# A change to a kernel

A Trainium2 kernel in Tile. Each change is traced through the code before it is run; then its result is given, and at the end why.

## The inputs

From the reference program:

~~~python
D_MODEL = 1024
BATCH = 1
SEQ = 256
DEPTH = 1
MEM_LEN = 256
MLA_NOPE = 128
MLA_ROPE = 64
MLA_V = 128
MLA_HEADS = D_MODEL // MLA_V
MLA_KV_RANK = 256
GLA_HEADS = 4
GLA_DK = D_MODEL // 2 // GLA_HEADS
GLA_DV = D_MODEL // GLA_HEADS
GLA_GATE_RANK = 16
GLA_GATE_NORMALIZER = 16.0
GLA_CHUNK = 64
MEM_HEADS = 4
MEM_DQK = 64
MEM_DV = D_MODEL // MEM_HEADS
N_BRANCHES = 3
D_FF = 4 * D_MODEL
ATTN_BLOCK = 128
ROPE_THETA = 10000.0
EPS = 1e-6
IN_SPLITS = (
    MLA_HEADS * (MLA_NOPE + MLA_ROPE),
    MLA_KV_RANK,
    MLA_ROPE,
    GLA_HEADS * GLA_DK,
    GLA_HEADS * GLA_DK,
    GLA_HEADS * GLA_DV,
    GLA_GATE_RANK,
    GLA_HEADS * GLA_DV,
    MEM_HEADS * MEM_DQK,
    N_BRANCHES * D_MODEL,
)
D_IN = sum(IN_SPLITS)
GRID_W = 64
CTX_LEN = 256
HEAD_DIM = 64
A_HEADS = 8
A_KV_HEADS = 2
A_GROUPS = A_HEADS // A_KV_HEADS
B_HEADS = 8
B_KV_HEADS = 2
B_GROUPS = B_HEADS // B_KV_HEADS
WINDOW = 128
BLOCK = 128
D_FF_2 = 2816
CONV_WIDTH = 3
LN_EPS = 1e-5
N_MOD = 6
def setup_inputs(seed=0):
    out = dict(first_inputs(seed))
    for name, value in second_inputs(seed + 1).items():
        if name != "x":
            out[name + "_2"] = value
    return out
def setup_inputs(seed=0):
    import zlib
    import numpy as np
    out = dict(_drawn_inputs(seed))
    spreads = {}
    factors = {'g_mix': 4.041,
     'b_gate': 8.0,
     'g_ckv': 8.0,
     'g_q_nope': 8.0,
     'g_k_nope': 8.0,
     'g_q_rope': 8.0,
     'g_k_rope': 8.0,
     'b_gla_gate': 8.0,
     'g_gla_out': 8.0,
     'g_mem': 8.0,
     'g_q_mem': 8.0,
     'g_k_mem': 8.0,
     'g_ffn': 3.334,
     'ctx_2': 8.0,
     'c_ctx_2': 6.141,
     'b_mod_2': 5.738,
     'b_in_2': 8.0,
     'attn_sink_2': 8.0,
     'q_norm_g_2': 8.0,
     'k_norm_g_2': 8.0,
     'w_branch_b_2': 2.958,
     'ln1_b_2': 2.876,
     'conv_b_2': 8.0,
     'ln2_b_2': 2.85}
    for name, (base, spread) in spreads.items():
        noise = np.random.default_rng([zlib.crc32(name.encode()), seed]).standard_normal(out[name].shape)
        drawn = base * np.exp(spread * noise) if base else spread * noise
        out[name] = jnp.asarray(drawn.astype(out[name].dtype))
    for name, factor in factors.items():
        out[name] = (out[name] * factor).astype(out[name].dtype)
    return out
~~~

## The kernel

This version passes the check below. Parts that the changes do not touch are left out, as marked.

~~~python
from contextlib import ExitStack
import numpy as np
import concourse.bass as bass
import concourse.tile as tile
from concourse import mybir
from concourse._compat import with_exitstack
F32 = mybir.dt.float32
F32R = mybir.dt.float32r
BF16 = mybir.dt.bfloat16
I32 = mybir.dt.int32
U8 = mybir.dt.uint8
AF = mybir.ActivationFunctionType
# ... lines 13 to 24 left out
HALF = 1024
# ... lines 26 to 40 left out
class Line:
    def __init__(self, gen, t):
        self.gen, self.t, self.done = gen, t, False
class Order:
    def __init__(self, nc):
        self.e = {"PE": 0.0, "A": 0.0, "V": 0.0, "G": 0.0}
        self.cur = Line(None, 0.0)
        self.lines = []
        self.raw = {"A": nc.scalar, "V": nc.vector, "G": nc.gpsimd}
    def charge(self, eng, us):
        start = max(self.e[eng], self.cur.t)
        self.e[eng] = self.cur.t = start + us
    def spawn(self, gen, t=None):
        line = Line(gen, self.e["PE"] if t is None else t)
        self.lines.append(line)
        return line
    def advance(self, line):
        prev, self.cur = self.cur, line
# ... lines 59 to 63 left out
        self.cur = prev
    def poll(self):
        while True:
            now = self.e["PE"]
            line = next((x for x in self.lines if x.t <= now), None)
            if line is None:
                return
            self.advance(line)
    def step(self):
        if not self.lines:
            return False
        line = min(self.lines, key=lambda x: x.t)
        self.e["PE"] = max(self.e["PE"], line.t)
        self.advance(line)
        return True
class Engine:
    def __init__(self, order, name):
        self.order, self.name, self.eng = order, name, order.raw[name]
    def __getattr__(self, op):
        f = getattr(self.eng, op)
        name, order = self.name, self.order
        def call(*args, **kw):
            o = kw.get("out", args[0] if args else None)
# ... lines 87 to 89 left out
            if op in ("reduce_max", "reduce_sum", "bn_stats"):
                src = kw.get("in_", args[1] if len(args) > 1 else o)
                n = 1
                for w in src.shape[1:]:
                    n *= w
            if name == "A":
                us = 0.2 + 0.00085 * n + (0.1 if kw.get("accum_out") is not None else 0)
            elif name == "V":
                us = 0.15 + 0.00106 * n
            elif kw.get("op") == ALU.pow:
# ... lines 100 to 108 left out
@with_exitstack
def kernel_body(ctx: ExitStack, tc: tile.TileContext, d, out):
    nc = tc.nc
    SY = nc.sync
    od = Order(nc)
    V, A, G = Engine(od, "V"), Engine(od, "A"), Engine(od, "G")
    const = ctx.enter_context(tc.tile_pool(name="const", bufs=1))
    wp = ctx.enter_context(tc.tile_pool(name="wp", bufs=3))
    big = ctx.enter_context(tc.tile_pool(name="big", bufs=8))
    midp = ctx.enter_context(tc.tile_pool(name="midp", bufs=8))
    t5p = ctx.enter_context(tc.tile_pool(name="t5p", bufs=15))
    tmp = ctx.enter_context(tc.tile_pool(name="tmp", bufs=24))
    psp = ctx.enter_context(tc.tile_pool(name="psp", bufs=1, space=PSUM))
    uid = [0]
    def nm(s):
        uid[0] += 1
        return f"{s}_{uid[0]}"
    banks = [psp.tile([128, 512], F32, tag=f"ps{i}", name=f"ps{i}") for i in range(8)]
    bank_free = {i: 0.0 for i in range(8)}
    bank_of = {}
    def bank():
        if not bank_free:
            return None
        i = min(bank_free, key=bank_free.get)
        t = bank_free.pop(i)
        od.cur.t = max(od.cur.t, t)
        bank_of[id(banks[i])] = i
        return banks[i]
    def free(*bs):
        for b in bs:
            bank_free[bank_of.pop(id(b))] = od.cur.t
    def n_free():
        return sum(t <= od.e["PE"] + 0.2 for t in bank_free.values())
    def until(cond):
        while not cond():
            od.cur.t = max(od.cur.t, od.e["PE"]) + 0.2
            yield
    def sm(w, name="s"):
        if w > 32:
            return t5p.tile([128, 512], F32, tag="C", name=nm(name))[:, :w]
        return tmp.tile([128, 32], F32, tag="s", name=nm(name))[:, :w]
    def t5(dt=F32, name="t5"):
        return t5p.tile([128, 512], dt, tag="C", name=nm(name))
    def mid(dt=F32, name="mid"):
        return midp.tile([128, 1024], dt, tag="B", name=nm(name))
    def bigt(dt=F32, name="big"):
        return big.tile([128, 2048], dt, tag="A", name=nm(name))
    def two(t):
        return t.rearrange("p (t v) -> p t v", t=2)
    def k_t(t):
        return t.rearrange("p (k t) -> p k t", t=T)
    def act3():
        return k_t(bigt(F32R, "ah")), k_t(bigt(F32R, "al"))
    def tok(t):
        return slice(t * 128, (t + 1) * 128)
    def mm(o, lhsT, rhs, start, stop):
        nc.tensor.matmul(o, lhsT=lhsT, rhs=rhs, start=start, stop=stop)
        n = 1
        for w in rhs.shape[1:]:
            n *= w
        if rhs.dtype == F32R:
            us = 0.00042 * n
        elif rhs.dtype == BF16:
            us = 0.00045 * n
        else:
            us = max(0.11, 0.00168 * n) * {32: 0.27, 64: 0.53}.get(lhsT.shape[-1], 1.0)
        od.charge("PE", us)
    def mm3(o, lh, ll, rh, rl, start, stop):
        mm(o, lh, rh, start, False)
        mm(o, lh, rl, False, False)
        mm(o, ll, rh, False, stop)
    def tp(o, src):
        nc.tensor.transpose(o, src, ident)
        od.charge("PE", 0.109)
    chunks = []
    st = {}
    def sub_engine(t):
        if st.get("calm") or max(od.e["V"], t) + 1.2 <= max(od.e["G"], t) + 2.7:
            return V
        return G
# ... lines 189 to 194 stand in the diff
                src, n = chunks[c][:2]
                raw = wp.tile([128, 2 * HALF], F32, tag="raw", name=nm("raw"))
                SY.dma_start(out=raw[:, :2 * n], in_=src)
# ... lines 198 to 203 stand in the diff
                n = chunks[c][1]
                raw, t = self.raws[c]
                src = raw[:, i * n:(i + 1) * n]
                th, tl, bufs = ("rawm", "macc", 2) if st.get("spare") and self.n_split % 5 > 2 else ("wh", "wl", 3)
# ... lines 208 to 215 stand in the diff
                    V.tensor_copy(h[:, :n], src)
                sub_engine(od.cur.t).tensor_tensor(
                    out=l[:, :n], in0=src, in1=h[:, :n].bitcast(F32), op=ALU.subtract)
                self.split[self.n_split] = (h[:, :n], l[:, :n], od.cur.t)
                od.cur = prev
                if i == 1:
                    self.raws.pop(c)
                self.n_split += 1
                self.dma((self.n_split // 2) + 3)
# ... lines 225 to 231 stand in the diff
        def take(self, n):
            i = self.n_next
            self.ahead(i + n)
            self.n_next += n
            return [self.split.pop(i + k) for k in range(n)]
    ws = Stream()
    lines = {}
    def track(key, line):
        lines.setdefault(key, []).append(line)
    def u_fm(x, post, key=None, nk=KT, quantum=2):
        while n_free() < 1:
            yield "wait"
        xh, xl = st[x]
        ps = bank()
        for c in range(2):
            h, l = ws.next()
            wh, wl = (a.rearrange("p (k c) -> p k c", k=nk) for a in (h, l))
            o = ps[:, c * 256:(c + 1) * 256]
            for k in range(nk):
                mm3(o, wh[:, k, :], wl[:, k, :], xh[:, k, :], xl[:, k, :], k == 0, k == nk - 1)
                if k % quantum == quantum - 1:
                    yield
        track(key, od.spawn(post(ps)))
    def u_tm(nh, n, x, post, key=None, nk=KT):
        while n_free() < 2:
            yield "wait"
        xh, xl = st[x]
        ps = [bank(), bank()]
        per = nk // nh
        for i in range(nh):
            h, l = ws.next()
            wh, wl = (a.rearrange("p (k c) -> p k c", k=per) for a in (h, l))
            for t in range(2):
                for k in range(per):
                    kk = i * per + k
                    o = ps[t][:, :n]
                    mm(o, xh[:, kk, tok(t)], wh[:, k, :], kk == 0, False)
                    mm(o, xh[:, kk, tok(t)], wl[:, k, :], False, False)
                    mm(o, xl[:, kk, tok(t)], wh[:, k, :], False, kk == nk - 1)
                    yield
                if i == nh - 1:
                    track(key, od.spawn(post(ps[t], t)))
    def u_out(ks, nk, xs):
        if ks[0] == 0:
            while n_free() < 4:
                yield "wait"
            st["po"] = [bank() for _ in range(4)]
        ps = st["po"]
        for k in ks:
            h, l = ws.next()
            xh, xl = xs(k)
            for t in range(2):
                for c in range(2):
                    o = ps[t * 2 + c]
                    cc = slice(c * 512, (c + 1) * 512)
                    mm(o, xh[:, tok(t)], h[:, cc], k == 0, False)
                    mm(o, xh[:, tok(t)], l[:, cc], False, False)
                    mm(o, xl[:, tok(t)], h[:, cc], False, k == nk - 1)
                    yield
    def u_out_last(ks, nk, xs, post, key):
        ps = st["po"]
        hs = ws.take(len(ks))
        for t in range(2):
            for i, k in enumerate(ks):
                h, l, ready_t = hs[i]
                xh, xl = xs(k)
                od.cur.t = max(od.cur.t, ready_t)
                for c in range(2):
                    o = ps[t * 2 + c]
                    cc = slice(c * 512, (c + 1) * 512)
                    mm(o, xh[:, tok(t)], h[:, cc], k == 0, False)
                    mm(o, xh[:, tok(t)], l[:, cc], False, False)
                    mm(o, xl[:, tok(t)], h[:, cc], False, k == nk - 1)
                    yield
                if t == 1:
                    ws.ahead(ws.n_next + i + 1)
            track(key, od.spawn(post(t, ps)))
    def u_tm_first(n, x, post, key):
        while n_free() < 2:
            yield "wait"
        xh, xl = st[x]
        ps = [bank(), bank()]
        hs = ws.take(3)
        per = KT // 4
        for t, first in ((0, True), (1, True), (0, False), (1, False)):
            while not (x, t) in st:
                yield "wait"
            if t == 0 and not first:
                hs = [ws.next() + (0.0,)]
            for i, (h, l, ready_t) in enumerate(hs):
                od.cur.t = max(od.cur.t, ready_t)
                wh, wl = (a.rearrange("p (k c) -> p k c", k=per) for a in (h, l))
                for k in range(per):
                    kk = (i if first else 3) * per + k
                    o = ps[t][:, :n]
                    mm(o, xh[:, kk, tok(t)], wh[:, k, :], kk == 0, False)
                    mm(o, xh[:, kk, tok(t)], wl[:, k, :], False, False)
                    mm(o, xl[:, kk, tok(t)], wh[:, k, :], False, kk == KT - 1)
                    yield
                if t == 1 and first:
                    ws.ahead(ws.n_next + i + 1)
            if not first:
                track(key, od.spawn(post(ps[t], t)))
    def need(*lines):
        while not all(x.done for x in lines):
            yield "wait"
    def run(main):
        line = Line(main, 0.0)
        while True:
            od.cur = line
            line.t = 0.0
            try:
                r = next(line.gen)
            except StopIteration:
# ... lines 346 to 351 stand in the diff
        while od.step():
            pass
    vec = const.tile([128, NVEC], F32, name="vec")
    row = const.tile([128, NROW], F32, name="row")
    cst = const.tile([128, NCST], F32, name="cst")
    lmask = const.tile([128, 8, 128], U8, name="lmask")
    def vc(name, i=0, n=1):
        a = VEC[name][0] + i
        return vec[:, a:a + n]
    def rw(name):
        return row[:, ROW[name][0]:ROW[name][1]]
    def cs(name):
        return cst[:, CST[name][0]:CST[name][1]]
    ident = cs("ident")
    neghalf = const.tile([128, 16], F32, name="neghalf")
    one = const.tile([128, 1], F32, name="one")
    identb = const.tile([128, 128], BF16, name="identb")
    maskb = const.tile([128, 3, 128], BF16, name="maskb")
    def rstd_of(ss, n, eps, scale):
        v = sm(n, "rv")
        G.tensor_scalar(out=v, in0=ss, scalar1=scale, scalar2=eps, op0=ALU.mult, op1=ALU.add)
        r = sm(n, "rr")
        G.tensor_tensor(out=r, in0=v, in1=neghalf[:, :n], op=ALU.pow)
        return r
    def split_act(src, hi, lo):
        A.copy(hi, src)
        V.tensor_tensor(out=lo, in0=src, in1=hi.bitcast(F32), op=ALU.subtract)
    def bc(ap, n):
        return ap.unsqueeze(2).to_broadcast([128, ap.shape[1], n])
    def heads(ap, w=64):
        return ap.rearrange("p (n w) -> p n w", w=w)
    def rms_rows(src, g_row, dst):
        ss = sm(1, "ss")
        A.activation(out=dst, in_=src, func=AF.Square, accum_out=ss)
        yield
        r = rstd_of(ss, 1, EPS, 1.0 / D)
        yield
        V.scalar_tensor_tensor(out=dst, in0=src, scalar=r, in1=g_row, op0=ALU.mult, op1=ALU.mult)
        yield
    def tm_to_fm(s, t, xh, xl, scale=None, bias=None, nk=KT):
        for k0 in range(0, nk, 4):
            m = min(4, nk - k0)
            yield from until(lambda: n_free() >= 1)
            ps = bank()
            for k in range(m):
                tp(ps[:, k * 128:(k + 1) * 128], s[:, (k0 + k) * 128:(k0 + k + 1) * 128])
            yield
            pv = ps[:, :m * 128].rearrange("p (k t) -> p k t", k=m)
            hi, lo = xh[:, k0:k0 + m, tok(t)], xl[:, k0:k0 + m, tok(t)]
            if scale is None:
                split_act(pv, hi, lo)
            else:
                fv = t5(name="tf")[:, :m * 128].rearrange("p (k t) -> p k t", k=m)
                for k in range(m):
                    A.activation(out=hi[:, k, :], in_=pv[:, k, :], func=AF.Identity, scale=scale(k0 + k),
                                 bias=bias(k0 + k) if bias else 0.0)
                    V.tensor_scalar(out=fv[:, k, :], in0=pv[:, k, :], scalar1=scale(k0 + k),
                                    scalar2=bias(k0 + k) if bias else 0.0, op0=ALU.mult, op1=ALU.add)
                V.tensor_tensor(out=lo, in0=fv, in1=hi.bitcast(F32), op=ALU.subtract)
            free(ps)
            yield
    def rope(src, n, ctab, stab, half, dst):
        w = n * 64
        a, b = sm(w if w > 32 else 64, "ra"), sm(w if w > 32 else 64, "rb")
        E2 = G if n > 2 else V
        V.tensor_tensor(out=heads(a), in0=heads(src), in1=ctab.unsqueeze(1).to_broadcast([128, n, 64]), op=ALU.mult)
        E2.tensor_tensor(out=heads(b), in0=heads(src), in1=stab.unsqueeze(1).to_broadcast([128, n, 64]), op=ALU.mult)
        yield
        def v(x):
            return x.rearrange("p (m two f) -> p m two f", two=2, f=half)
        av, bv, ov = v(a), v(b), v(dst)
        V.tensor_tensor(out=ov[:, :, 0, :], in0=av[:, :, 0, :], in1=bv[:, :, 1, :], op=ALU.subtract)
        V.tensor_tensor(out=ov[:, :, 1, :], in0=av[:, :, 1, :], in1=bv[:, :, 0, :], op=ALU.add)
        yield
    def head_rms(src, n, w, dst):
        sq = sm(n * w, "sq")
        A.activation(out=sq, in_=src, func=AF.Square)
        yield
        ss = sm(n, "hs")
        V.reduce_sum(ss, heads(sq, w), axis=AX.X)
# ... lines 432 to 434 left out
        V.tensor_tensor(out=heads(dst, w), in0=heads(src, w), in1=bc(r, w), op=ALU.mult)
    def to_T(src, dst, t, scale=None):
        n = src.shape[1] // 128
        yield from until(lambda: n_free() >= 1)
        pt = bank()
        for i in range(n):
            tp(pt[:, i * 128:(i + 1) * 128], src[:, i * 128:(i + 1) * 128])
        yield
        pv = pt[:, :n * 128].rearrange("p (i t) -> p i t", i=n)
        if scale is None:
# ... lines 445 to 458 left out
    def prologue():
# ... lines 460 to 467 left out
        G.memset(neghalf, -0.5)
        G.memset(one, 1.0)
# ... lines 470 to 476 left out
    def rope_tables():
# ... lines 478 to 486 left out
            V.tensor_scalar(out=ang[:, t, :], in0=cs("inv"), scalar1=pos[:, t:t + 1], scalar2=None, op0=ALU.mult)
        kk_ = const.tile([128, 2, 32], F32, name="kk_")
        V.tensor_scalar(out=kk_, in0=ang, scalar1=float(1.0 / (2 * np.pi)), scalar2=None, op0=ALU.mult)
        V.tensor_scalar(out=kk_, in0=kk_, scalar1=12582912.0, scalar2=None, op0=ALU.add)
        V.tensor_scalar(out=kk_, in0=kk_, scalar1=-12582912.0, scalar2=None, op0=ALU.add)
        for cc in (C1, C2, C3):
            V.scalar_tensor_tensor(out=ang, in0=kk_, scalar=-cc, in1=ang, op0=ALU.mult, op1=ALU.add)
        V.tensor_scalar(out=ang, in0=ang, scalar1=3.141592, scalar2=-3.141592, op0=ALU.min, op1=ALU.max)
        yield
        sin1 = const.tile([128, 2, 32], F32, name="sin1")
        cos1 = const.tile([128, 2, 32], F32, name="cos1")
        A.activation(out=sin1, in_=ang, func=AF.Sin)
        A.activation(out=cos1, in_=ang, func=AF.Sin, scale=0.5)
        yield
        V.tensor_tensor(out=cos1, in0=cos1, in1=cos1, op=ALU.mult)
        V.tensor_scalar(out=cos1, in0=cos1, scalar1=-2.0, scalar2=1.0, op0=ALU.mult, op1=ALU.add)
        for which, tb in (("c", cos1), ("s", sin1)):
            for q, g in (("q", "gq_rope"), ("k", "gk_rope")):
                o = const.tile([128, 2, 64], F32, name=f"tab_{q}_{which}")
                for hf in range(2):
                    V.tensor_tensor(out=o[:, :, hf * 32:(hf + 1) * 32], in0=tb,
                                    in1=rw(g)[:, hf * 32:(hf + 1) * 32].unsqueeze(1).to_broadcast([128, 2, 32]),
                                    op=ALU.mult)
                tabs[q, which] = o
        ax = cs("ax").rearrange("p (w t f) -> p w t f", w=2, t=2)
        for i, which in enumerate(("c", "s")):
            tabs["a", which] = ax[:, i]
            for q, g in (("q2", "qn2"), ("k2", "kn2")):
                o = const.tile([128, 2, 64], F32, name=f"tab_{q}_{which}")
                V.tensor_tensor(out=o, in0=ax[:, i], in1=rw(g).unsqueeze(1).to_broadcast([128, 2, 64]), op=ALU.mult)
                tabs[q, which] = o
        bgh = const.tile([128, 24], F32, name="bgh")
        V.tensor_scalar(out=bgh, in0=vc("b_gate", 0, 24), scalar1=0.5, scalar2=None, op0=ALU.mult)
        bg2 = const.tile([128, 16], F32, name="bg2")
        V.tensor_scalar(out=bg2, in0=vc("b_g2", 0, 16), scalar1=0.5, scalar2=None, op0=ALU.mult)
        ggh = const.tile([128, 2], F32, name="ggh")
        V.tensor_scalar(out=ggh, in0=vc("g_gla", 0, 2), scalar1=0.5, scalar2=None, op0=ALU.mult)
        st["bgh"], st["bg2"], st["ggh"] = bgh, bg2, ggh
        cT = const.tile([128, 8, 2], F32, name="cT")
        G.memset(ones, 1.0)
        for i, name in enumerate(("c", "cc")):
            th = sm(8, "cth")
            A.activation(out=th, in_=vc(name, 0, 8), func=AF.Tanh, scale=0.5)
            V.scalar_tensor_tensor(out=th, in0=th, scalar=1.0, in1=vc(name, 0, 8), op0=ALU.add, op1=ALU.mult)
            V.tensor_scalar(out=cT[:, :, i], in0=th, scalar1=0.5, scalar2=None, op0=ALU.mult)
        st["cv"] = cT
    mod = const.tile([128, 48, 2], F32, name="mod")
    ones = const.tile([128, 128], F32, name="ones")
    def mod_worker():
        steps = [(m, k) for m in MOD_ORDER for k in range(8)]
        raws, at = {}, {}
        def load(i):
            if i < len(steps):
                m, k = steps[i]
                raws[i] = wp.tile([128, 1024], F32, tag="rawm", name=nm("rawm"), bufs=2)
                at[i] = max(od.cur.t, od.e["A"]) + 4.0
                nc.scalar.dma_start(out=raws[i], in_=d["w_mod"][m, k])
        load(0)
        od.cur.t += 4.0
        yield
        for i, (m, k) in enumerate(steps):
            load(i + 1)
            yield from until(lambda: od.cur.t >= at[i])
            yield from until(lambda: od.e["V"] <= od.e["PE"] + (0.2 if m not in st["urgent"] else 2.0))
            if k == 0:
                if m == 2:
                    yield from until(lambda: "ffn1" in st)
                back = i // 8 - (1 if m < 2 or MOD_ORDER[i // 8 - 1] < 2 else 2)
                if back >= 0:
                    yield from until(lambda: ready(("mod", MOD_ORDER[back])))
                accs = [wp.tile([128, 1024], F32, tag="macc", name=nm("macc"), bufs=2) for _ in range(2 if m < 2 else 1)]
            src = raws.pop(i)
            for v, acc in enumerate(accs):
                c = st["cv"][:, k, v:v + 1]
                if k == 0:
                    V.tensor_scalar(out=acc, in0=src, scalar1=c, scalar2=None, op0=ALU.mult)
                else:
                    V.scalar_tensor_tensor(out=acc, in0=src, scalar=c, in1=acc, op0=ALU.mult, op1=ALU.add)
            od.cur.t = max(od.cur.t, od.e["PE"]) + 1.0
            yield
            if k == 7:
                track(("mod", m), od.spawn(mod_post(m, accs), max(od.cur.t, od.e["V"]) + MODP))
        yield from until(lambda: ready(*(("mod", m) for m in range(6))))
        st["spare"] = True
    def mod_post(m, accs):
        if m in (2, 5):
            if "gate_r" not in st:
                st["gate_r"] = two(bigt(name="gate_r"))
            gb = mid(name="gb")
            nc.gpsimd.dma_start(out=gb, in_=d["b_mod_rows"][m // 3])
            for g in range(2):
                yield from until(lambda: n_free() >= 1)
                cc = slice(g * 512, (g + 1) * 512)
                pg = bank()
                mm(pg, ones, accs[0][:, cc], True, True)
                yield
                V.tensor_tensor(out=st["gate_r"][:, m // 3, cc], in0=pg, in1=gb[:, cc], op=ALU.add)
                free(pg)
            return
        yield from until(lambda: n_free() >= 1)
        ps = bank()
        n = 0
        for acc in accs:
            for g in range(2):
                mm(ps[32 * n:32 * n + 32, :], ones[:, 0:32], acc[:, g * 512:(g + 1) * 512], True, True)
                n += 1
        yield
        rows = t5(name="mrow")
        A.copy(rows[:32 * n], ps[:32 * n])
        free(ps)
        yield
        yield from until(lambda: n_free() >= 1)
        pt = bank()
        for i in range(4):
            nc.tensor.transpose(pt[:, i * 128:i * 128 + 32 * n], rows[:32 * n, i * 128:(i + 1) * 128], ident[:32 * n, :32 * n])
            od.charge("PE", 0.109)
        yield
        for v in range(len(accs)):
            for g in range(2):
                f = m * 8 + g * 4
                src = pt.rearrange("p (i q r) -> p i q r", i=4, q=4)[:, :, 2 * v + g, 0]
                V.tensor_tensor(out=mod[:, f:f + 4, v], in0=src, in1=vc("b_mod", f, 4), op=ALU.add)
        free(pt)
        if m in (1, 4):
            V.tensor_scalar(out=mod[:, m * 8:m * 8 + 8, :len(accs)], in0=mod[:, m * 8:m * 8 + 8, :len(accs)],
                            scalar1=1.0, scalar2=None, op0=ALU.add)
        if m == 4:
            sc2 = const.tile([128, 8], F32, name="sc2")
            V.tensor_tensor(out=sc2, in0=vc("ln1_g", 0, 8), in1=mod[:, 32:40, 0], op=ALU.mult)
            sh2 = const.tile([128, 8], F32, name="sh2")
            V.tensor_tensor(out=sh2, in0=vc("ln1_b", 0, 8), in1=mod[:, 32:40, 0], op=ALU.mult)
            V.tensor_tensor(out=sh2, in0=sh2, in1=mod[:, 24:32, 0], op=ALU.add)
            st["sc2"], st["sh2"] = sc2, sh2
    def p_odd(ps, t):
        if t == 0:
            st["kz"] = k_t(t5(name="kz"))
            G.memset(st["kz"], 0.0)
            st["ck"] = (k_t(t5(F32R, "ckh")), k_t(t5(F32R, "ckl")))
            st["aT"] = t5(name="aT")[:, :T]
            G.memset(st["aT"], 0.0)
        od_ = sm(336, "odd")
        A.copy(od_, ps[:, :336])
        free(ps)
        ss = sm(2, "oss")
        junk = sm(256, "oj")
        A.activation(out=junk, in_=od_[:, 0:256], func=AF.Square, accum_out=ss[:, 0:1])
        A.activation(out=junk[:, :64], in_=od_[:, 256:320], func=AF.Square, scale=2.0, accum_out=ss[:, 1:2])
        yield
        r = rstd_of(ss, 2, EPS, 1.0 / 256)
        yield
        cn = sm(256, "cn")
        V.tensor_scalar(out=cn, in0=od_[:, 0:256], scalar1=r[:, 0:1], scalar2=None, op0=ALU.mult)
        V.tensor_scalar(out=od_[:, 256:320], in0=od_[:, 256:320], scalar1=r[:, 1:2], scalar2=None, op0=ALU.mult)
        yield
        yield from tm_to_fm(cn, t, st["ck"][0], st["ck"][1], scale=lambda k: vc("g_ckv", k), nk=2)
        kd = sm(192, "kd")
        yield from rope(od_[:, 256:320], 1, tabs["k", "c"][:, t, :], tabs["k", "s"][:, t, :], 32, kd[:, 0:64])
        V.tensor_copy(kd[:, 64:128], kd[:, 0:64])
        V.memset(kd[:, 128:160], 1.0)
        V.tensor_copy(kd[:, 128:144], od_[:, 320:336])
        yield
        yield from until(lambda: n_free() >= 1)
        pt = bank()
        tp(pt[:, 0:128], kd[:, 0:128])
        tp(pt[0:32, 128:256], kd[:, 128:160])
        yield
        A.copy(st["kz"][0:64, 0, tok(t)], pt[0:64, 0:128])
# ... lines 654 to 695 left out
    def p_sr(g):
        def post(ps, t):
            th = t5(name="th")
            A.activation(out=th, in_=ps, func=AF.Tanh, scale=0.5)
            yield
            V.scalar_tensor_tensor(out=st["sr"][:, t, g * 512:(g + 1) * 512], in0=th, scalar=1.0, in1=ps,
# ... lines 702 to 710 left out
    def softmax(views, groups, scale, outs):
# ... lines 712 to 717 left out
        V.tensor_scalar(out=nmx, in0=mx, scalar1=-scale, scalar2=None, op0=ALU.mult)
# ... lines 719 to 728 left out
        for p, g in zip(outs, groups):
            for i in range(g):
                G.tensor_scalar(out=p[:, i, :], in0=p[:, i, :], scalar1=rc[:, o:o + 1], scalar2=1.0,
# ... lines 732 to 834 left out
    def c_gla(h):
# ... lines 836 to 853 left out
        for l0 in (0, 4):
            ll = slice(l0, l0 + 4)
            G.tensor_tensor(out=xk[:, ll, :], in0=eE[:, ll, :], in1=kg[:, h, :].unsqueeze(1).to_broadcast([128, 4, T]), op=ALU.mult)
            V.tensor_tensor(out=xq[:, ll, :], in0=eE[:, ll, :], in1=qg[:, h, :].unsqueeze(1).to_broadcast([128, 4, T]), op=ALU.mult)
        AT = sm(384, "AT")
        G.memset(AT[:, 0:256], 0.0)
# ... lines 860 to 935 left out
        V.tensor_tensor(out=y, in0=y, in1=o, op=ALU.add)
        yield
        u = st.pop(("g1", j))
        V.scalar_tensor_tensor(out=u, in0=u, scalar=1.0, in1=pt, op0=ALU.add, op1=ALU.mult)
# ... lines 940 to 947 left out
        A.activation(out=yh[:, jj, :], in_=yv, func=AF.Copy, scale=0.5)
        yield
        V.scalar_tensor_tensor(out=yl[:, jj, :], in0=yv, scalar=0.5, in1=yh[:, jj, :].bitcast(F32),
                               op0=ALU.mult, op1=ALU.subtract)
# ... lines 952 to 1000 left out
    def put_k(src, kst, jt):
        dup = sm(256, "dup")
        dv = dup.rearrange("p (c e f) -> p c e f", c=2, e=2)
        for e in range(2):
            V.tensor_copy(dv[:, :, e, :], heads(src))
# ... lines 1006 to 1044 left out
    def p_q2(br):
        def post(ps, t):
# ... lines 1047 to 1058 left out
            for h0 in (0, 4):
                qd = t5(name="qd")
                qv = qd.rearrange("p (h e f) -> p h e f", h=4, e=2)
                for e in range(2):
                    G.tensor_copy(qv[:, :, e, :], heads(qr[:, h0 * 64:h0 * 64 + 256]))
# ... lines 1064 to 1075 left out
    def c_head(br, t, c, g, pT):
# ... lines 1077 to 1087 left out
        V.reduce_max(mx, s, axis=AX.X)
# ... lines 1089 to 1096 left out
        A.activation(out=p, in_=s, func=AF.Exp, scale=0.125, bias=nmx, accum_out=sums)
# ... lines 1098 to 1105 left out
        G.tensor_scalar(out=p, in0=p, scalar1=rc, scalar2=1.0, op0=ALU.mult, op1=ALU.mult)
# ... lines 1107 to 1119 left out
    def attn2(order, worker, n_workers):
        for i, (br, t, c, g) in enumerate(order):
# ... lines 1122 to 1124 left out
            yield from until(lambda: st.get(("go", br)))
# ... lines 1126 to 1186 left out
        V.bn_aggr(out=mv, in_=stt)
# ... lines 1188 to 1190 left out
    def c_x3(t, po):
        xr, mean, r = yield from layer_stats(po, t, st["x2"])
        yield
        st["calm"] = t == 0
# ... lines 1195 to 1202 left out
        yield from until(lambda: not st["calm"])
        G.tensor_tensor(out=x3[:, t, :], in0=xn, in1=st["lnr"][0], op=ALU.mult)
        G.tensor_tensor(out=x3[:, t, :], in0=x3[:, t, :], in1=st["lnr"][1], op=ALU.add)
# ... lines 1206 to 1245 left out
    def add(unit, *srcs, key=None, n=0):
        expect[key] = expect.get(key, 0) + n
        plan.append(unit)
        chunks.extend(srcs)
# ... lines 1250 to 1255 left out
    def wait_for(*keys):
        def g():
            while not ready(*keys):
                yield "wait"
        plan.append(g)
    def ready(*keys):
        return all(len(lines.get(key, ())) >= max(1, expect.get(key, 0)) and all(x.done for x in lines[key]) for key in keys)
    def wait_until(cond):
        def g():
            while not cond():
                yield "wait"
        plan.append(g)
    def add_tm(src, i, x, post, key, mods=0):
        add(lambda: u_tm(4, 512, x, post, key), (src[2 * i], HALF), (src[2 * i + 1], HALF), key=key, n=2)
    def add_fm(src, x, post, key):
        add(lambda: u_fm(x, post, key), (src, HALF), key=key, n=1)
    add(lambda: u_tm(4, 336, "h", p_odd, "odd"), (d["w_odd"][0], 672), (d["w_odd"][1], 672), key="odd", n=2)
    def start_mem():
# ... lines 1274 to 1284 left out
        for t in range(2):
            track("mem", od.spawn(chain(t), od.e["PE"] + 4.0))
        st["kzm"] = k_t(mid(name="kzm"))
        G.memset(st["kzm"], 0.0)
# ... lines 1289 to 1296 left out
    add(lambda: u_tm(2, 256, "h", p_norm_T(lambda: st["qmT"], 64, vc("g_q_mem"), "qm"), "qm"), (d["w_qm"], HALF), key="qm", n=2)
    wait_for("mem")
    add(lambda: u_tm(2, 256, "mem", p_km, "km"), (d["w_km"], HALF), key="km", n=2)
# ... lines 1300 to 1319 left out
    for g in range(4):
# ... lines 1321 to 1324 left out
        add(lambda post=post: u_tm(1, 512, "ck", post, "kv", nk=2), *([(d["w_ukv"][g // 2], HALF)] if g % 2 == 0 else []),
# ... lines 1326 to 1378 left out
    for i in range(4):
# ... lines 1380 to 1383 left out
        srcs = [(d["w_o"][i], HALF)]
# ... lines 1385 to 1407 left out
    for i in range(16):
        add_fm(d["w_up"][i], "h2", p_up(i), ("up", i))
        if i > 0:
            wait_for(("up", i - 1))
            add(lambda i=i: u_out([2 * i - 2, 2 * i - 1][:31 - 2 * i], 32, lambda k: tuple(a[:, k % 2, :] for a in st["f", k // 2])),
                (d["w_down"][i - 1], HALF))
# ... lines 1414 to 1418 left out
    add(lambda: u_out_last([29, 30, 31], 32, lambda k: tuple(a[:, k % 2, :] for a in st["f", k // 2]), c_x2, "x2"),
        (d["w_down"][15], HALF), key="x2", n=2)
    add(lambda: u_tm_first(512, "u", p_kv(False), "kv2"), (d["w_in_2_tm"][0], HALF), (d["w_in_2_tm"][1], HALF), key="kv2", n=2)
# ... lines 1422 to 1457 left out
    for i in range(4):
        wait_for(("br", i))
        srcs = [(d["w_out_2"][i], HALF, lambda: st["gate_r"][:, 0, :])]
        if i < 3:
            add(lambda i=i: u_out([2 * i, 2 * i + 1][:5 - 2 * i], 8, xs_m), *srcs)
        else:
            call(start_v)
            call(lambda: st.update(calm=True))
# ... lines 1466 to 1485 left out
    add(lambda: u_tm_first(512, "v", p_up2_tm, "up2_tm"), (d["w_up_2_tm"][0], HALF), (d["w_up_2_tm"][1], HALF))
    for i in range(2, N_FF2):
        add_fm(d["w_up_2"][i - 2], "v", p_up2(i), ("up2", i))
        if i > 0 and i % 2 == (i == N_FF2 - 1) and i != N_FF2 - 2:
            j = i // 2 - 1
            wait_for(("up2", 2 * j + 1))
            add(lambda i=i, j=j: u_out([2 * j, 2 * j + 1][:N_FF2 - i], N_FF2, xs_f2), (d["w_down_2"][j], HALF, gate5))
    wait_for(("up2", N_FF2 - 1))
    call(lambda: st.update(calm=True))
    add(lambda: u_out_last([N_FF2 - 3, N_FF2 - 2, N_FF2 - 1], N_FF2, xs_f2, c_out, "out"), (d["w_down_2"][N_FF2 // 2 - 1], HALF, gate5))
    pro = prologue()
    load_small()
    ws.dma(3)
    def first_splits():
        ws.ahead(2)
# ... lines 1501 to 1528 left out
def _constants():
# ... lines 1530 to 1548 left out
    tl = []
    for l, s in enumerate(LEVELS[:7]):
        lm[:, l, :] = (a // (2 * s) == b // (2 * s)) & (a % (2 * s) < s) & (b % (2 * s) >= s)
        mid = b // (2 * s) * (2 * s) + s
        tl.append(np.where(b >= mid, (a >= mid) & (a <= b), (a > b) & (a < mid)))
    lm[:, 7, :] = np.eye(128)
    t7 = [a > b, a <= b]
    tm = np.concatenate(tl[:4] + tl[4:] + [t7[0]] + tl[4:] + [t7[1]], axis=1).astype(np.float32)
    return c, lm, np.ascontiguousarray(tm)
def _layout(i):
# ... lines 1559 to 1565 left out
    for name, src in (("g_ckv", "g_ckv"),
# ... lines 1567 to 1569 left out
        pv(name, _col(i[src][0]))
# ... lines 1571 to 1652 left out
~~~

## The check

Each version is built for the chip and then run in the instruction-level simulator with its race detector on. The run must end, and the outputs must be finite and agree with the reference within bounds. A version can fail by a data race, a semaphore race, a deadlock, NaN or inf, wrong values, a read of memory that it has not written, or a refusal by the build. The simulator fills memory that was never written with NaN and refuses most reads of bytes that still belong to an earlier tile. Tile gives a tile its slot at its first write; tiles of one tag take their slots in the order in which the code first writes them, while other ready work may be reordered; a deadlock over slots is found when the kernel is built.

## Change 1, to the kernel above

~~~diff
--- before.py
+++ after.py
@@ -189,6 +189,7 @@
     class Stream:
         def __init__(self):
             self.raws, self.n_dma, self.n_split, self.n_next, self.split, self.t_dma = {}, 0, 0, 0, {}, 3.0
+            self.n_fold = 0
         def dma(self, upto):
             while self.n_dma < min(upto, len(chunks)):
                 c = self.n_dma
@@ -198,6 +199,24 @@
                 self.t_dma = max(self.t_dma, od.e["PE"]) + 2.8 * n / HALF
                 self.raws[c] = (raw, self.t_dma)
                 self.n_dma += 1
+        def fold(self, upto):
+            while self.n_fold < upto:
+                c, i = divmod(self.n_fold, 2)
+                if len(chunks[c]) > 2:
+                    src = self.raws[c][0][:, i * HALF:(i + 1) * HALF]
+                    sub_engine(od.cur.t).tensor_tensor(out=src, in0=src, in1=chunks[c][2](), op=ALU.mult)
+                self.n_fold += 1
+        def idle(self):
+            now = od.e["PE"]
+            prev, od.cur = od.cur, Line(None, now)
+            c = self.n_fold // 2
+            if c in self.raws and self.raws[c][1] <= now and od.e["G"] <= now and not st.get("calm"):
+                self.fold(self.n_fold + 1)
+            c = self.n_split // 2
+            if (st.get("spare") and self.n_split < self.n_next + 5 and c in self.raws and self.raws[c][1] <= now
+                    and od.e["V"] <= now and od.e["A"] <= now):
+                self.ahead(self.n_split + 1)
+            od.cur = prev
         def ahead(self, upto):
             while self.n_split < min(upto, 2 * len(chunks)):
                 c, i = divmod(self.n_split, 2)
@@ -208,8 +227,7 @@
                 h = wp.tile([128, HALF], F32R, tag=th, name=nm("wh"), bufs=bufs)
                 l = wp.tile([128, HALF], F32R, tag=tl, name=nm("wl"), bufs=bufs)
                 prev, od.cur = od.cur, Line(None, t)
-                if len(chunks[c]) > 2:
-                    sub_engine(t).tensor_tensor(out=src, in0=src, in1=chunks[c][2](), op=ALU.mult)
+                self.fold(self.n_split + 1)
                 if od.e["A"] <= od.e["V"] + 0.8:
                     A.copy(h[:, :n], src)
                 else:
@@ -225,7 +243,7 @@
         def next(self):
             i = self.n_next
             self.n_next += 1
-            self.ahead(i + (5 if st.get("spare") else 3))
+            self.ahead(i + 3)
             h, l, t = self.split.pop(i)
             od.cur.t = max(od.cur.t, t)
             return h, l
@@ -346,6 +364,7 @@
                 break
             od.cur = Line(None, 0.0)
             od.poll()
+            ws.idle()
             if r == "wait":
                 if not od.step():
                     raise RuntimeError("nothing to wait for")
~~~

### Trace

1. The diff, hunk by hunk.
   - `__init__` gains `n_fold`.
   - `fold(upto)` multiplies a half of a `raw` tile in place by `chunks[c][2]()`. `idle()` may fold one half early, and may split one half early into tags `wh`/`wl` (3 slots) or `rawm`/`macc` (2 slots).
   - `ahead` replaces its inline multiply by `self.fold(self.n_split + 1)`.
   - `next` always looks 3 halves ahead, no longer 5 under `spare`.
   - `run` calls `ws.idle()` after each `od.poll()`. No PSUM bank and no new tag is touched.

2. Fold counting. Does every gated half get exactly one multiply? `n_fold` and `n_split` start at 0. In `ahead`, at `n_split = 0`, `fold(1)` handles half 0 and gives `n_fold = 1`. At `n_split = 7`, with idle folds already at `n_fold = 9`, `fold(8)` does nothing, and halves 7 and 8 were each multiplied once. `self.n_fold += 1` runs for ungated halves too. After each split `n_fold >= n_split`, so no half is skipped or repeated. This closes on that counter.

3. Slice width. The old source was `raw[:, i * n:(i + 1) * n]`; fold uses `i * HALF`. These differ only for `n != 1024`, such as 672 in `w_odd`. Those entries have two elements, and `len(chunks[c]) > 2` skips them. The printed gated entries, `w_out_2` and `w_down_2`, all give `HALF`. Half 1 is columns 1024 to 2047 of a [128, 2048] tile, in bounds.

4. Does fold find the raw tile? Inside `ahead`, `self.raws.pop(c)` comes after the fold of `i == 1`, and the fold counter is then already past chunk c. In `idle`, `c in self.raws` guards both the fold and the split. After the last chunk, c equals `len(chunks)` and is not a key. The DMA that writes the tile is emitted before `self.raws[c]` is set, so fold reads written bytes. The modelled time only steers emission; Tile adds the real wait on the DMA.

5. Order within a half. A fold reads and writes `src`; later `A.copy(h, src)` or `V.tensor_copy`, then the subtraction, read it. The fold always precedes them in the code, so Tile tracks read after write, across G and V too. G with fp32 SBUF operands is legal; neither operand is PSUM. An early fold cannot hit a half already split, by step 2.

6. Raw slots. After `n_split` becomes 2(c+1), `self.dma((self.n_split // 2) + 3)` loads chunk c+3 into the slot of c, whose fold and split readers are already emitted. With `n_split = 2c + 1` the limit is c+3 exclusive, so chunks c, c+1 and c+2 occupy the three slots. Idle folding allocates nothing. Closed.

7. Split slots. How many halves can be live? With `next()` taking i, `n_next = i + 1`, and idle permits `n_split < i + 6`. Half i+5 may therefore be emitted while half i still has matmuls to come: six halves against 3 + 2 slots. Before the change `ahead(i + 5)` stopped at i+4. For i = 100, half 105 has 105 % 5 = 0 and returns to a `wh` slot, that of half 100. It is requested in the code before the last matmuls of 100.

8. Is that a cycle or an overwrite? Tile's release of half 100 depends on all its accessors, the later matmuls included. The first write of 105 waits for that release, so no bytes are overwritten. For a cycle, a remaining matmul of 100 would have to need 105. Those matmuls read `xh`, `xl`, h and l of 100, and write a bank acquired earlier. None reads 105. Other ready work may go past the blocked `A.copy`, so the activation engine is not closed to posts.

9. A longer hold is `u_out_last`. `take(3)` gives i, i+1, i+2, and `n_next = i + 3`. Idle may emit up to i+7, and i+5, i+6, i+7 need the slots of the three held halves. They are released after the t = 1 matmuls, which need `xs(k)` and `st["po"]`, neither fed by a new split. The same holds for `u_tm_first`: held j to j+2 wait for `(x, 1)`, produced by a post line. Half j+3, needed next, is requested before j+5, so tag order does not put it behind the blocked one. A post stalled behind a blocked split would close a cycle only under fixed program order, and ready work may be reordered.

10. Descendants of a blocked split: raw DMA c+3, its folds, and so the release of `gate_r`. Could a matmul of a held half need the slot of `gate_r` in tag `A`? The late allocations of that tag are partly in left-out lines. The last fold belongs to `w_down_2`, and the printed unit after it is only the final `u_out_last`. No printed edge leads back.

11. The switch to `spare`. The worker sets it after all six `("mod", m)` lines are done, so every reader of `rawm` and `macc` is already emitted. From then n % 5 of 3 or 4 uses the two-slot tags. A `wh` request soon after the switch may target a half only three back, later in the code order than comfortable, but an earlier half again, so step 8 applies. Idle splitting requires `st.get("spare")`, so it never competes with the modulation worker.

12. Is the gate written before an early fold? Idle folding is not tied to `spare`. It may reach chunk `n_split // 2 + 2`, some halves beyond the old lead. `gate_r` row 0 comes from `mod_post(2)`, which starts once `"ffn1" in st`; row 1 from `mod_post(5)`. A fold before those writes would be a missing key or a read of unwritten bytes. Any guard around `w_out_2`, and `MOD_ORDER`, are left out. On the printed part, the first MLP has 16 `w_up` and 16 `w_down` chunks at about 5 modelled microseconds of PE each, some 160 in total. The worker's 48 steps cost a few microseconds each. After it come the `kv2` chunks and the left-out attention and branch chunks before `w_out_2`, and 4 `w_out_2`, the `w_up_2_tm` chunks and one `w_up_2` before `gate5` is met. The extra lead is under about 6 halves. The margin looks large, though no printed line proves it.

13. `next` with 3. `ahead(i + 3)` always covers half i, so `self.split.pop(i)` succeeds. If idle has split further, `ahead` loops zero times. `take(3)` calls `ahead(i + 3)`, which also covers its keys. `u_out_last` calls `ws.ahead(ws.n_next + i + 1)`, harmless when already met.

14. Line bookkeeping. `idle` saves and restores `od.cur`; the inner `ahead` does likewise. `need`-style waits rely on `od.step()`, which idle does not alter. Charging V, A or G early shifts modelled times and hence emission order, but data conditions stay in `ready`, `n_free` and `st` tests.

15. Weighing. Arithmetic is the same multiply once per half. The riskiest new access is the sixth live split of step 7, closed by the release depending on all accessors and by no matmul needing the newer half. The remaining risk is a slot deadlock from changed emission order, then a fold before `gate_r` is written. Neither follows from the printed lines. The forecast is that the version passes.

Verdict before the run: it passes the check (chance of passing: 77 in 100).

### Result

The version deadlocked.

~~~text
DeadlockException: Deadlock detected!
Tile raw_831_5226 (needed by I-5227, InstDMACopy from kernel.py::198) is waiting for a slot of tag 'raw' of pool 'wp' (bufs=3); all of that tag's slots are held by raw_809_5101, raw_814_5126, raw_826_5204.
Tile wh_829_5222 (needed by I-5224, InstTensorCopy from kernel.py::105) is waiting for a slot of tag 'rawm' of pool 'wp' (bufs=2); all of that tag's slots are held by wh_810_5109, wh_827_5212.
If the tiles on a line above must be live at the same time, raise bufs= for their tag or give some of them another tag.
  line 1667, in kernel: with tile.TileContext(nc) as tc:
~~~

## Trying a fix

The first message line has `raw_831` waiting behind `raw_809`, whose chunk is freed only by the split writing `wh_829`. The second has `wh_829` wanting a `rawm` slot held by `wh_810` and `wh_827`. By the naming order `wh_829` is five halves after `wh_810`: a sixth live half on five slots. `self.n_split < self.n_next + 5` in `idle` allows it. After `take(3)` moves `n_next` past three unread halves, it allows eight. `u_out_last` then still has the t = 1 matmuls of its held halves to write, so the last matmuls of the held half can follow posts written after the blocked split; that this unit closed the cycle is likely, not printed. The lead must count from the oldest half in use. The `% 5` choice also misplaces tags just after `spare` begins, so it is anchored there.

~~~diff
--- before.py
+++ after.py
@@ -191,4 +191,5 @@
             self.raws, self.n_dma, self.n_split, self.n_next, self.split, self.t_dma = {}, 0, 0, 0, {}, 3.0
             self.n_fold = 0
+            self.low = 0
         def dma(self, upto):
             while self.n_dma < min(upto, len(chunks)):
@@ -214,5 +215,5 @@
                 self.fold(self.n_fold + 1)
             c = self.n_split // 2
-            if (st.get("spare") and self.n_split < self.n_next + 5 and c in self.raws and self.raws[c][1] <= now
+            if (st.get("spare") and self.n_split < self.low + 5 and c in self.raws and self.raws[c][1] <= now
                     and od.e["V"] <= now and od.e["A"] <= now):
                 self.ahead(self.n_split + 1)
@@ -224,5 +225,5 @@
                 raw, t = self.raws[c]
                 src = raw[:, i * n:(i + 1) * n]
-                th, tl, bufs = ("rawm", "macc", 2) if st.get("spare") and self.n_split % 5 > 2 else ("wh", "wl", 3)
+                th, tl, bufs = ("rawm", "macc", 2) if st.get("spare") and (self.n_split - st["spare_at"]) % 5 < 2 else ("wh", "wl", 3)
                 h = wp.tile([128, HALF], F32R, tag=th, name=nm("wh"), bufs=bufs)
                 l = wp.tile([128, HALF], F32R, tag=tl, name=nm("wl"), bufs=bufs)
@@ -244,4 +245,5 @@
             i = self.n_next
             self.n_next += 1
+            self.low = i
             self.ahead(i + 3)
             h, l, t = self.split.pop(i)
@@ -250,4 +252,5 @@
         def take(self, n):
             i = self.n_next
+            self.low = i
             self.ahead(i + n)
             self.n_next += n
@@ -587,4 +590,5 @@
                 track(("mod", m), od.spawn(mod_post(m, accs), max(od.cur.t, od.e["V"]) + MODP))
         yield from until(lambda: ready(*(("mod", m) for m in range(6))))
+        st["spare_at"] = ws.n_split
         st["spare"] = True
     def mod_post(m, accs):
~~~

With `low` at the oldest half in use, `idle` stops at `low + 4`. That half takes the slot of `low - 1`, whose matmuls are already written, and this holds through `take(3)` as well. Anchoring the tag choice makes every later half reuse the slot of the half five before it, from the switch onward. No tile is added. The emission order shifts, so a slot cycle in left-out code or an early fold of a gate could still show; that risk is moderate. Chance of passing: 77 in 100.

The patched version passed the check.

The run confirms that the slot deadlock is gone; the patched version was not run on a chip. The patch cures the fault, giving up only the sixth and later halves of `idle`'s lead. That `u_out_last` closed the cycle was an inference, not printed, and no run tested the anchored tags alone. "Every later half" is false: the first two after the switch reuse the worker's `rawm` and `macc` slots. `idle`'s early fold still lacks a guard for `gate_r`.

## Why change 1 failed

The deciding rule: a half split before the last reader of its slot's previous half is in the code deadlocks if that reader waits, directly or through other tiles, for work held behind the blocked split. Splitting only after that reader is written keeps the reader clear of the split. Before the change `ahead(i + 5)` stopped at half i+4, and the calls in `u_out_last` and `u_tm_first` looked further only after the matmuls of each held half. Which instruction kept the old readers back is not named.

On a chip. The build stops while the instructions are being ordered, so no program exists and nothing reaches a chip.

The trace in hindsight. Step 7 had the fault: "six halves against 3 + 2 slots". Step 8 dismissed it with "None reads 105" and "Other ready work may go past the blocked `A.copy`". It looked only for a direct data edge and assumed that reordering would always carry the old readers past a blocked first write. Step 9 found the wider reach to i+7 and leaned on the same assumption.

Step 11 was also too quick. Just after `spare` is set, a `wh` request can take the slot of the half three back, possibly still unread under idle's bound; step 8 does not cover that. The patched version starts the cycle at `st["spare_at"]`.

Step 12's concern about the early fold remains in the patched version, whose idle fold is unchanged; its check passed. No run isolates that concern.

To carry over. When a change prefetches further into rotating slots, compute for the furthest admitted tile which older tile owned its slot, and check that this tile's last reader is already written in the code, counting from the oldest held tile rather than the next index. Where it is not, follow what that reader waits for through posts, banks and slots, and do not close the inversion on the hope of reordering.
